# A change to a kernel

A Trainium2 kernel in raw Bass. Each change is traced through the code before it is run; then its result is given, and at the end why.

## The inputs

From the reference program:

~~~python
D_MODEL = 1024
BATCH = 1
SEQ = 256
DEPTH = 2
EXPAND = 2
MIX_W = EXPAND * D_MODEL
A_W = MIX_W // 2
B_W = MIX_W - A_W
POOL_WINDOWS = (2, 4, 8, 16)
POOL_GROUPS = len(POOL_WINDOWS)
POOL_CH = A_W // POOL_GROUPS
CONV_K = 31
IN0_W = A_W + 2 * B_W + MIX_W
HEAD_DIM = 64
N_HEADS = D_MODEL // HEAD_DIM
ATT_W = N_HEADS * HEAD_DIM
IN1_W = 4 * ATT_W
MOBA_BLOCK = 256
MOBA_TOPK = 3
Q_CHUNK = 32
N_EVEN = (DEPTH + 1) // 2
N_ODD = DEPTH // 2
EPS = 1e-6
kernel_name = "hybrid_pool_conformer_moba_block"
_drawn_inputs = setup_inputs
def setup_inputs(seed: int = 0) -> dict:
    key = jax.random.key(seed)
    ks = jax.random.split(key, 20)
    f32 = jnp.float32
    nrm = lambda k, shape, scale: jax.random.normal(k, shape, f32) * scale
    return {
        "x": nrm(ks[0], (BATCH, SEQ, D_MODEL), 1.0),
        "norm0_g": 1.0 + nrm(ks[1], (N_EVEN, D_MODEL), 0.05),
        "w_in0": nrm(ks[2], (N_EVEN, D_MODEL, IN0_W), D_MODEL ** -0.5),
        "pool_w": nrm(ks[3], (N_EVEN, POOL_GROUPS, POOL_CH, POOL_CH), POOL_CH ** -0.5),
        "pool_scale": 1.0 + nrm(ks[4], (N_EVEN, A_W), 0.1),
        "conv_w": nrm(ks[5], (N_EVEN, CONV_K, B_W), CONV_K ** -0.5),
        "conv_b": nrm(ks[6], (N_EVEN, B_W), 0.02),
        "cnorm_g": 1.0 + nrm(ks[7], (N_EVEN, B_W), 0.05),
        "cnorm_b": nrm(ks[8], (N_EVEN, B_W), 0.02),
        "w_out0": nrm(ks[9], (N_EVEN, MIX_W, D_MODEL), 0.5 * MIX_W ** -0.5),
        "norm1_g": 1.0 + nrm(ks[10], (N_ODD, D_MODEL), 0.05),
        "w_in1": nrm(ks[11], (N_ODD, D_MODEL, IN1_W), D_MODEL ** -0.5),
        "q_norm_g": 1.0 + nrm(ks[12], (N_ODD, HEAD_DIM), 0.05),
        "k_norm_g": 1.0 + nrm(ks[13], (N_ODD, HEAD_DIM), 0.05),
        "w_out1": nrm(ks[14], (N_ODD, ATT_W, D_MODEL), 0.5 * ATT_W ** -0.5),
    }
def setup_inputs(seed=0):
    import zlib
    import numpy as np
    out = dict(_drawn_inputs(seed))
    spreads = {}
    factors = {'norm0_g': 3.293,
     'pool_scale': 3.115,
     'conv_b': 8.0,
     'cnorm_g': 7.703,
     'cnorm_b': 8.0,
     'norm1_g': 6.1,
     'q_norm_g': 8.0,
     'k_norm_g': 8.0}
    for name, (base, spread) in spreads.items():
        noise = np.random.default_rng([zlib.crc32(name.encode()), seed]).standard_normal(out[name].shape)
        drawn = base * np.exp(spread * noise) if base else spread * noise
        out[name] = __import__('jax').numpy.asarray(drawn.astype(out[name].dtype))
    for name, factor in factors.items():
        out[name] = (out[name] * factor).astype(out[name].dtype)
    return out
~~~

## The kernel

This version passes the check below. Parts that the changes do not touch are left out, as marked.

~~~python
from contextlib import ExitStack
import concourse.bass as bass
from concourse import mybir
F32 = mybir.dt.float32
F32R = mybir.dt.float32r
ALU = mybir.AluOpType
ACT = mybir.ActivationFunctionType
AX_X = mybir.AxisListType.X
P = 128
S = 256
D = 1024
KD = D // P
TT = S // P
HEADS, DH = 16, 64
TAPS = 31
PAD = TAPS - 1
EPS = 1e-6
UNIT = 2048
UC = UNIT // KD
WINDOWS = (2, 4, 8, 16)
APAD = 16
FAR = 1.0e30
BG = [2 * i for i in range(4)]
BV = [2 * i + 1 for i in range(4)]
A = [8 + g for g in range(4)]
ZB = [12 + i for i in range(4)]
PW = 16
ZA = [17 + i for i in range(4)]
# ... lines 29 to 43 stand in the diff
NV = CW + KD * TAPS
IC = 0
DIST = IC + 4 * 15
IDN = DIST + 384
QSC = IDN + P
NC = QSC + KD
# ... lines 50 to 65 stand in the diff
BUILD = range(2, 8)
PER_BUILD = 6
LEAD = 6
PRODUCTS = 4
LAST_PRODUCT = ZA[0] - 1
def conv_order():
    first = [(g, k) for g in (0, 2) for k in range(1, TAPS)]
    second = [(g, k) for g in (1, 3) for k in range(1, TAPS)]
# ... lines 74 to 77 left out
def conv_plan():
    plan, last, used, count, rest = {}, {}, [], 0, conv_order()
    for n in range(BV[1], OA[0] + 1):
        plan[n] = []
        budget = LONG_SLOT if n in (A[2] + 1, ZB[0] + 1) else SLOT
        while rest and (budget > 0 or n == OA[0]):
            g, k = rest[0]
            tiles = CONV_GROUPS[g]
            pair = tiles[0] // 2
# ... lines 87 to 105 left out
EARLY = (BG[0], BV[0]), (Z1[0], Z1[1])
def hybrid_trunk(nc, xT, w, vec, const, out):
    with ExitStack() as ctx:
        def sb(name, shape, dt=F32):
            return ctx.enter_context(nc.sbuf_tensor(name, shape, dt))
        def sem(name):
            return ctx.enter_context(nc.semaphore(name))
# ... lines 113 to 126 stand in the diff
        u_lo = sb("u_lo", [P, PAD + S], F32R)
        root = sb("root", [P, S])
        rinv = sb("rinv", [P, S])
        V_ = sb("params", [P, NV])
        C_ = sb("consts", [P, NC])
        ones = sb("ones", [P, P])
        eps = sb("eps", [P, 1])
        primed = sb("primed", [P, 8])
        mhalf = sb("mhalf", [P, 8])
        qscale = sb("qscale", [P, KD])
        ident = C_[:, IDN:IDN + P]
        dist = C_[:, DIST:DIST + 384]
        scratch = sb("scratch", [P, 12800])
        at = 0
        def part(n):
            nonlocal at
            v = scratch[:, at:at + n]
            at += n
            return v
# ... lines 146 to 149 left out
        SG = part(2 * S)
        AP = part(2 * (APAD + S)).rearrange("p (c t) -> p c t", c=2)
        W1 = part(2 * (APAD + S)).rearrange("p (c t) -> p c t", c=2)
        W2 = part(2 * (APAD + S)).rearrange("p (c t) -> p c t", c=2)
        FX = part(2 * 15).rearrange("p (c t) -> p c t", c=2)
        assert at <= 12800
        PR = SZ[:, 0:KD, :]
# ... lines 157 to 166 stand in the diff
        pT = part(2 * 384).rearrange("p (b c) -> p b c", b=2)
        oz = part(2 * S).rearrange("p (b c) -> p b c", b=2)
        ss = part(2 * 8).rearrange("p (b c) -> p b c", b=2)
        sr = part(2 * 8).rearrange("p (b c) -> p b c", b=2)
        si = part(2 * 8).rearrange("p (b c) -> p b c", b=2)
        nmax = part(2 * 2).rearrange("p (b c) -> p b c", b=2)
        den = part(2 * 2).rearrange("p (b c) -> p b c", b=2)
        rden = part(2 * 2).rearrange("p (b c) -> p b c", b=2)
        assert at <= 12800
        bank = [ctx.enter_context(nc.psum_tensor(f"bank{i}", [P, 512], F32)) for i in range(8)]
        TR, SC, PV = bank[4], (bank[5], bank[6]), bank[7]
        x_in = [sem(f"x_in{i}") for i in range(2)]
        vec_in, const_in, stored = sem("vec_in"), sem("const_in"), sem("stored")
        raw_in = [sem(f"raw_in{i}") for i in range(RAW)]
        ones_set, pads_set, qs_set = sem("ones_set"), sem("pads_set"), sem("qs_set")
        hi_cut, lo_cut = sem("hi_cut"), sem("lo_cut")
        unit_done = sem("unit_done")
# ... lines 184 to 199 left out
        sz1_ready = sem("sz1_ready")
        qk_sq, qk_ss, qk_sr, qk_si, qk_normed = (
            sem("qk_sq"), sem("qk_ss"), sem("qk_sr"), sem("qk_si"), sem("qk_normed"))
        qk_turned, qk_out, v_out = sem("qk_turned"), sem("qk_out"), sem("v_out")
        scored, neg_ready, exped, rden_ready, prob_ready = (
            sem("scored"), sem("neg_ready"), sem("exped"), sem("rden_ready"), sem("prob_ready"))
        p_turned, p_out, pv_done, oz_ready, ozhi_ready, ozlo_ready = (
            sem("p_turned"), sem("p_out"), sem("pv_done"), sem("oz_ready"), sem("ozhi_ready"), sem("ozlo_ready"))
        block = ctx.enter_context(nc.Block())
        def diagonals(k):
            pair = (ya_hi, ya_lo) if k < CONV_CUT else (yb_hi, yb_lo)
            c, a = (k % CONV_CUT) // 2, P * (k % 2)
            return [t[:, c, a:a + P] for t in pair]
        def column(c, n=1):
            return V_[:, c:c + n]
        def halves(t, slot, half):
            return t[:, slot, half * (UNIT // 2):(half + 1) * (UNIT // 2)]
        @block.sync
        def _(sp):
            for i in range(2):
                sp.dma_start(X[:, 4 * i:4 * i + 4, :], xT[:, 4 * i:4 * i + 4, :]).then_inc(x_in[i], 16)
            for n in range(NU):
                m = n - RAW
                if m >= 0:
                    if m in NATIVE:
# ... lines 225 to 231 stand in the diff
                sp.wait_ge(x_updated, 4 + m + 1)
                sp.dma_start(out[:, 2 * m:2 * m + 2, :], X[:, 2 * m:2 * m + 2, :]).then_inc(stored, 16)
            sp.wait_ge(stored, 64)
        @block.gpsimd
        def _(pool):
            nc.gpsimd.memset(ones[:, :], 1.0 / D).then_inc(ones_set, 1)
# ... lines 238 to 246 left out
            for r in range(8):
                pool.wait_ge(qk_ss, r + 1)
                nc.gpsimd.tensor_scalar(sr[:, r % 2, :], ss[:, r % 2, :], EPS, None, ALU.add).then_inc(qk_sr, 1)
                pool.wait_ge(qk_sr, r + 1)
                nc.gpsimd.tensor_tensor(si[:, r % 2, :], sr[:, r % 2, :], mhalf[:, :], ALU.pow).then_inc(qk_si, 1)
        @block.scalar
        def _(act):
# ... lines 254 to 265 stand in the diff
                act.wait_ge(rms_sum, n)
                nc.scalar.activation(root[:, :], source[:, 0:S], ACT.Sqrt, bias=eps[:, 0:1]).then_inc(root_ready, 1)
            primings = 0
            def prime(func):
                nonlocal primings
                nc.scalar.activation(primed[:, primings:primings + 1], eps[:, :], func)
                primings += 1
            def high_h(step, m):
                act.wait_ge(h_ready, 4 * step + m + 1)
                to = h_hi if step % 2 else ya_hi
                nc.scalar.copy(to[:, 2 * m:2 * m + 2, :], H[:, 2 * m:2 * m + 2, :]).then_inc(hhi_ready, 1)
# ... lines 277 to 289 left out
            nc.scalar.copy(taps_hi[:, :], column(CW + TAPS * CONV_PE, TAPS)).then_inc(taps_cut, 1)
# ... lines 291 to 297 left out
            def build_diagonals(first, last):
                for k in range(first, min(last, TAPS)):
                    for part, t in zip(diagonals(k), (taps_hi, taps_lo)):
                        nc.scalar.mul(part, ident, t[:, k:k + 1].bitcast(F32)).then_inc(diag_ready, 1)
            for n in range(1, OA[0] + 1):
                if n + 2 != CUTS[2]:
                    cut_hi(n + 2)
                if n in BUILD:
                    if n == BUILD[0]:
                        act.wait_ge(taps_cut, 2)
                        act.wait_ge(const_in, 16)
                        act.wait_ge(unit_done, BV[0] + 1)
# ... lines 310 to 312 left out
                if n - 1 in ZA:
                    i = n - 1 - ZA[0]
                    if OA[i] not in NATIVE:
                        act.wait_ge(ya_ready, i + 1)
                        nc.scalar.copy(ya_hi[:, 2 * i:2 * i + 2, :], SZ[:, 2 * i:2 * i + 2, :]).then_inc(yahi_ready, 1)
                if n in ZB:
# ... lines 319 to 322 left out
                    nc.scalar.copy(yb_hi[:, 2 * g:2 * g + 2, :], YP[:, 2 * g:2 * g + 2, :]).then_inc(phi_ready, 1)
                for tiles, k, product, _, _ in CONV_PLAN.get(n, ()):
                    if product is None:
                        continue
                    if product >= PRODUCTS:
                        act.wait_ge(tap, PRODUCT_USED[product - PRODUCTS])
# ... lines 329 to 332 left out
                if n in BG:
                    i = n // 2
                    act.wait_ge(unit_done, n + 1)
                    if i >= 1:
                        act.wait_ge(u_ready, i)
                    nc.scalar.activation(SG[:, :], bank[n % 4][:, :], ACT.Sigmoid).then_inc(sig_ready, 1)
                if n in BG[1:] or n == A[0]:
                    for c in (n - 2, n - 1):
                        if c == n - 2:
                            act.wait_ge(u_ready, n // 2)
                        if c == CONV_PE:
                            nc.scalar.copy(u_hi[:, :], U[:, c, :]).then_inc(uhi_ready, 1)
                        else:
                            nc.scalar.activation(V[:, c, :], U[:, c, 0:S], ACT.Identity, bias=column(CB + c),
                                                 scale=column(CW + TAPS * c)).then_inc(first_tap, 1)
                if n in A:
                    g = n - A[0]
                    act.wait_ge(unit_done, n + 1)
# ... lines 351 to 354 left out
                    nc.scalar.copy(AP[:, :, APAD:APAD + S],
                                   bank[n % 4][:, :].rearrange("p (c t) -> p c t", c=2)).then_inc(a_ready, 1)
                if n in ZB or n in ZA:
                    i = n - ZB[0] if n in ZB else n - ZA[0]
                    c = (KD if n in ZB else 0) + 2 * i
                    act.wait_ge(unit_done, n + 1)
                    nc.scalar.activation(SZ[:, c:c + 2, :], bank[n % 4][:, :].rearrange("p (c t) -> p c t", c=2),
                                         ACT.Silu).then_inc(sz_ready, 1)
                if n == ZB[1]:
                    act.wait_ge(conv_done, 2)
                    nc.scalar.activation(V[:, CONV_PE, :], bank[5][:, 0:S], ACT.Identity,
                                         bias=column(CB + CONV_PE)).then_inc(conv_out, 1)
                if n == PW:
                    act.wait_ge(unit_done, n + 1)
                    act.wait_ge(plo_ready, 4)
                    for e in range(KD):
                        nc.scalar.mul(YP[:, e, :], bank[4 + e // 2][:, S * (e % 2):S * (e % 2) + S],
                                      column(PS + e)).then_inc(yp_ready, 1)
# ... lines 373 to 381 left out
            for m in range(5):
                for c in (2 * m, 2 * m + 1) if m < 4 else ():
                    act.wait_ge(normed, m + 1)
                    nc.scalar.activation(V[:, c, :], V[:, c, :], ACT.Silu, bias=column(CBETA + c),
                                         scale=column(CG + c)).then_inc(swished, 1)
                if m >= 1 and OB[m - 1] not in NATIVE:
                    act.wait_ge(yb_ready, m)
                    nc.scalar.copy(yb_hi[:, 2 * m - 2:2 * m, :], SZ[:, KD + 2 * m - 2:KD + 2 * m, :]).then_inc(ybhi_ready, 1)
# ... lines 390 to 402 left out
            def head_exp(h):
                for t, (a, b) in enumerate(((0, 128), (128, 384))):
                    act.wait_ge(neg_ready, 2 * h + t + 1)
                    if h >= 2 and t == 0:
                        act.wait_ge(p_turned, h - 1)
                    nc.scalar.activation(prob[:, h % 2, a:b], neg[:, h % 2, a:b], ACT.Exp, scale=-1.0,
                                         bias=nmax[:, h % 2, t:t + 1],
                                         accum_out=den[:, h % 2, t:t + 1]).then_inc(exped, 1)
            def head_turn_out(h):
                act.wait_ge(p_turned, h + 1)
                if h >= 2:
                    act.wait_ge(pv_done, h - 1)
                nc.scalar.copy(pT[:, h % 2, :], TR[:, 0:384]).then_inc(p_out, 1)
# ... lines 416 to 434 stand in the diff
                to = SZ1[:, 2 * i:2 * i + 2, :]
                if n in EARLY[1]:
                    late_gate(1, i, to, ACT.Silu, sz1_ready)
                else:
# ... lines 439 to 485 stand in the diff
                if n >= NU or n in NATIVE:
                    return
# ... lines 488 to 495 stand in the diff
                last.then_inc(h_ready, 1)
            def low_h(step, m):
                dve.wait_ge(hhi_ready, 4 * step + m + 1)
                hi, lo = (h_hi, h_lo) if step % 2 else (ya_hi, ya_lo)
                nc.vector.tensor_tensor(lo[:, 2 * m:2 * m + 2, :], H[:, 2 * m:2 * m + 2, :],
                                        hi[:, 2 * m:2 * m + 2, :].bitcast(F32), ALU.subtract).then_inc(hlo_ready, 1)
# ... lines 502 to 519 left out
            def over_rms(layer):
                if layer == 0:
                    dve.wait_ge(unit_done, BG[0] + 1)
# ... lines 523 to 529 left out
            def scale_late(layer, i, dst):
                n = EARLY[layer][i]
                dve.wait_ge(unit_done, n + 1)
                nc.vector.tensor_tensor(dst, bank[n % 4][:, :].rearrange("p (c t) -> p c t", c=2),
                                        rinv[:, :].unsqueeze(1).to_broadcast([P, 2, S]), ALU.mult).then_inc(late, 1)
# ... lines 535 to 545 left out
            nc.vector.tensor_tensor(taps_lo[:, :], column(CW + TAPS * CONV_PE, TAPS), taps_hi[:, :].bitcast(F32),
                                    ALU.subtract).then_inc(taps_cut, 1)
# ... lines 548 to 551 left out
            def window_sums(g):
                width = WINDOWS[g]
                dve.wait_ge(a_ready, g + 1)
                src = AP
                count = sum(lv + 2 for lv in range(g))
                for lv in range(g + 1):
# ... lines 558 to 562 left out
                    nc.vector.tensor_tensor(dst[:, :, lo:APAD + S], src[:, :, lo:APAD + S],
                                            src[:, :, lo - shift:APAD + S - shift], ALU.add).then_inc(win, 1)
                    src = dst
# ... lines 566 to 572 left out
                nc.vector.tensor_tensor(FX[:, :, 0:F], src[:, :, APAD:APAD + F], inv, ALU.mult).then_inc(win, 1)
                dve.wait_ge(win, count + g + 2)
                nc.vector.tensor_tensor(YP[:, 2 * g:2 * g + 2, 0:F], FX[:, :, 0:F], AP[:, :, APAD:APAD + F],
                                        ALU.subtract).then_inc(pooled, 1)
# ... lines 577 to 599 left out
            for n in range(1, OA[0] + 1):
# ... lines 601 to 634 left out
                if m in ZA and OA[i] not in NATIVE:
                    dve.wait_ge(yahi_ready, pairs_cut(OA, i + 1))
                    nc.vector.tensor_tensor(ya_lo[:, 2 * i:2 * i + 2, :], SZ[:, 2 * i:2 * i + 2, :],
                                            ya_hi[:, 2 * i:2 * i + 2, :].bitcast(F32), ALU.subtract).then_inc(yalo_ready, 1)
# ... lines 639 to 642 left out
            def normalise(m):
                nc.vector.tensor_tensor(V[:, 2 * m:2 * m + 2, :], V[:, 2 * m:2 * m + 2, :],
                                        rinv[:, :].unsqueeze(1).to_broadcast([P, 2, S]), ALU.mult).then_inc(normed, 1)
# ... lines 646 to 649 left out
            def low_yb(m):
                if OB[m] in NATIVE:
                    return
                dve.wait_ge(ybhi_ready, pairs_cut(OB, m + 1))
                nc.vector.tensor_tensor(yb_lo[:, 2 * m:2 * m + 2, :], SZ[:, KD + 2 * m:KD + 2 * m + 2, :],
                                        yb_hi[:, 2 * m:2 * m + 2, :].bitcast(F32), ALU.subtract).then_inc(yblo_ready, 1)
# ... lines 656 to 671 left out
            def residual(m, layer):
                if m < 3:
                    dve.wait_ge(bank_closed, 3 * layer + m + 1)
                else:
                    dve.wait_ge(unit_done, (Z1[0], NU)[layer])
# ... lines 677 to 693 left out
            def head_bias(h):
                slope = 2.0 ** (-8.0 * (h + 1) / HEADS)
                dve.wait_ge(scored, h + 1)
                if h >= 2:
                    dve.wait_ge(exped, 2 * h - 2)
                for t, (a, b) in enumerate(((0, 128), (128, 384))):
                    nc.vector.tensor_tensor_reduce(neg[:, h % 2, a:b], dist[:, a:b], SC[h % 2][:, a:b], slope, 3.0e38,
                                                   ALU.add, ALU.min,
                                                   nmax[:, h % 2, t:t + 1]).then_inc(neg_ready, 1)
            def head_scale(h):
                dve.wait_ge(exped, 2 * h + 2)
                nc.vector.reciprocal(rden[:, h % 2, :], den[:, h % 2, :]).then_inc(rden_ready, 1)
                dve.wait_ge(rden_ready, h + 1)
                for t, (a, b) in enumerate(((0, 128), (128, 384))):
                    nc.vector.tensor_scalar(prob[:, h % 2, a:b], prob[:, h % 2, a:b], rden[:, h % 2, t:t + 1], None,
                                            ALU.mult).then_inc(prob_ready, 1)
            def heads_gate(pair):
                dve.wait_ge(pv_done, 2 * pair + 2)
                if pair >= 2:
                    dve.wait_ge(ozlo_ready, pair - 1)
                    dve.wait_ge(ozhi_ready, pair - 1)
                if pair == 0:
                    dve.wait_ge(sz1_ready, 4)
                nc.vector.tensor_tensor(oz[:, pair % 2, :], PV[:, 0:S], SZ1[:, pair, :], ALU.mult).then_inc(oz_ready, 1)
            def heads_lo(pair):
# ... lines 719 to 774 stand in the diff
        def _(pe):
            def product(dst, stationary, moving, start, stop):
                (wh, wl), (ah, al) = stationary, moving
                nc.tensor.matmul(dst, wh, ah, start=start, stop=False, skip_group_check=True)
                nc.tensor.matmul(dst, wh, al, start=False, stop=False, skip_group_check=True)
                return nc.tensor.matmul(dst, wl, ah, start=False, stop=stop, skip_group_check=True)
            def arrived(n, half):
                if n in NATIVE:
                    if half == 0:
                        pe.wait_ge(raw_in[n % RAW], 16 * (n // RAW + 1))
# ... lines 785 to 791 stand in the diff
                    arrived(n, k // 4)
                if h_wait == 0 and n in NATIVE:
                    if k % 2 == 0:
                        pe.wait_ge(h_ready, k // 2 + 1)
                elif h_wait is not None and k % 2 == 0:
                    pe.wait_ge(hlo_ready, 4 * h_wait + k // 2 + 1)
                hi, lo = (ya_hi, ya_lo) if n in EARLY[0] + EARLY[1] else (h_hi, h_lo)
                for c in range(2):
                    a = k * UC + c * P
                    wr, wp = piece(n, a, a + P)
                    dst = bank[n % 4][:, c * S:c * S + S]
                    start, stop = k == 0 and c == 0, k == KD - 1
                    if n in NATIVE:
                        last = nc.tensor.matmul(dst, wr, H[:, k, :], start=start, stop=stop, skip_group_check=True)
                    else:
# ... lines 807 to 820 stand in the diff
                a = kt * D + m * P
                wr, wp = piece(n, a, a + P)
                y_hi, y_lo = y
                dst = bank[acc + m // 2][:, S * (m % 2):S * (m % 2) + S]
                if n in NATIVE:
                    return nc.tensor.matmul(dst, wr, SZ[:, (KD if n in OB else 0) + tile, :],
# ... lines 827 to 880 left out
            last.then_inc(unit_done, 1)
# ... lines 882 to 897 left out
            for i, n in enumerate(OA):
# ... lines 899 to 908 left out
                last.then_inc(unit_done, 1)
# ... lines 910 to 912 left out
            for i in range(2):
# ... lines 914 to 916 left out
                else:
                    pe.wait_ge(yblo_ready, pairs_cut(OB, i + 1))
# ... lines 919 to 922 left out
                last.then_inc(unit_done, 1)
            def closing(units, y, first_tile, acc, ready):
# ... lines 925 to 928 left out
                for m in range(KD):
                    for u, n in enumerate(units):
                        for kt in range(2):
                            last = out_product(n, kt, m, y, first_tile + 2 * u + kt, acc, False, u == len(units) - 1 and kt == 1)
                        if m == KD - 1 and u == 0 and len(units) == 2:
                            last.then_inc(unit_done, 1)
                    if m % 2 == 1 and m < KD - 1:
                        last.then_inc(bank_closed, 1)
                last.then_inc(unit_done, 1)
            closing(OB[2:], (yb_hi, yb_lo), 4, 4, (yblo_ready, pairs_cut(OB, 4)))
            for n in Z1:
                if n % 4 == 0:
                    pe.wait_ge(root_ready, 3)
                for k in range(KD):
                    channel_step(n, k, {Z1[0]: 2, Z1[2]: 3}.get(n))
                    if n == Z1[0] and k == 1:
# ... lines 945 to 972 stand in the diff
                turn_bank_free()
                for i, (a, b) in enumerate(((0, 0), (128, 128), (256, 256))):
                    last = nc.tensor.transpose(TR[:, a:a + P], prob[:, h % 2, b:b + P], ident)
# ... lines 976 to 1023 stand in the diff
                    pe.wait_ge(ozlo_ready, 2 * i + kt + 1)
# ... lines 1025 to 1040 stand in the diff
            for m in range(KD):
                out_product(O1[3], 0, m, (ya_hi, ya_lo), 6, 0, False, False)
            pe.wait_ge(ozlo_ready, 8)
            arrived(O1[3], 1)
            for m in range(KD):
                last = out_product(O1[3], 1, m, (ya_hi, ya_lo), 7, 0, False, True)
                if m % 2 == 1:
                    last.then_inc(bank_closed if m < KD - 1 else unit_done, 1)
def kernel(x, norm0_g, w_in0, pool_w, pool_scale, conv_w, conv_b, cnorm_g, cnorm_b, w_out0,
# ... lines 1050 to 1080 left out
    scale = -DH ** -0.5 * 2.0 ** (8.0 * (heads + 1) / HEADS)
# ... lines 1082 to 1094 left out
~~~

## The check

Each version is built for the chip and then run in the instruction-level simulator with its race detector on. The run must end, and the outputs must be finite and agree with the reference within bounds. A version can fail by a data race, a semaphore race, a deadlock, NaN or inf, wrong values, a read of memory that it has not written, or a refusal by the build. The simulator fills memory that was never written with NaN and refuses most reads of bytes that still belong to an earlier tile. The race detector takes semaphore waits and drains, with what follows from them, as order. Queue order serves between TensorE's matmuls and transposes, except in the row-tile case below; on another engine it does not order a compute instruction's write after an earlier compute instruction's read, whatever the distance. It also counts as data races, when nothing orders them, two engines on one PSUM bank and 32-partition quadrant, reads included; two matmuls from different row tiles of one tiling mode into one bank and quadrant; and two Pool instructions in which different Q7 cores both read or both write the same 16 partitions, the cores being counted from each operand's start partition. A wait on an engine's compute instruction covers its earlier compute instructions. Most reads of SBUF or PSUM bytes last written under another tensor's name are refused, padding included.

## Change 1, to the kernel above

~~~diff
--- before.py
+++ after.py
@@ -29,15 +29,16 @@
 OA = [21 + i for i in range(4)]
 OB = [25 + i for i in range(4)]
 Z1 = [29 + i for i in range(4)]
-KU = [33 + 3 * j for j in range(4)]
-QU = [34 + 3 * j for j in range(4)]
-VU = [35 + 3 * j for j in range(4)]
+KU = [33, 39]
+QU = [35, 41]
+VU = [37, 43]
+PAIRS = [33 + 2 * i for i in range(6)]
 O1 = [45 + i for i in range(4)]
 NU = 49
 NATIVE = frozenset((0, 5, 7, 9, 11, 13, 15, 17, 21, 22, 25))
 WARM = 20
 RAW = 4
-CUT = 3
+CUT = 4
 G0, PS, CB, CG, CBETA, G1 = (8 * i for i in range(6))
 GQ, GK = 48, 49
 CW = 50
@@ -50,16 +51,32 @@
 def cut_index(n):
     return sum(1 for m in range(n) if m not in NATIVE)
 CUTS = [n for n in range(NU) if n not in NATIVE]
+def stored_at(n):
+    if not PAIRS[0] <= n < O1[0]:
+        return n
+    pair, second = divmod(n - PAIRS[0], 2)
+    octet, kind = divmod(pair, 3)
+    return PAIRS[0] + 3 * (2 * octet + second) + kind
+def cut_slot(n):
+    return cut_index(n) % 3 if n < Z1[0] else (n - Z1[0]) % 4
+def released(n):
+    return n + 1 if n < PAIRS[0] or n >= O1[0] else PAIRS[(n - PAIRS[0]) // 2] + 2
+def slot_free(n):
+    if n == Z1[3]:
+        return released(OB[3])
+    before = [m for m in CUTS if m < n and cut_slot(m) == cut_slot(n)]
+    return released(before[-1]) if before else None
 def pairs_cut(units, i):
     return sum(1 for n in units[:i] if n not in NATIVE)
-STEPS = 24
-CUT_HI_AT, CUT_LO_AT = 2, 5
-SUM_AT, NORM_AT = 0, 4
-KT_AT, QT_AT = 15, STEPS + 1
-def head_steps(j):
-    gap, to_turn, to_values, first = (6, 7, 10, 4) if j < 3 else (4, 6, 9, 3)
-    scores = [gap * i + first for i in range(4)]
+STEPS = 48
+CUT_HI_AT, CUT_LO_AT = (3, 9), (5, 11)
+SUM_AT, NORM_AT = (0, 1), (5, 8)
+KT_AT, QT_AT = (26, 32), (STEPS - 6, STEPS - 3)
+def head_steps(octet):
+    gap, to_turn, to_values, first = (4, 7, 10, 3) if octet == 0 else (3, 6, 9, 11)
+    scores = [gap * i + first + octet * VAL_STEP for i in range(8)]
     return scores, [s + to_turn for s in scores], [s + to_values for s in scores]
+VAL_STEP = 32
 CONV_GROUPS = ((0, 1), (2, 3), (4, 5), (6,))
 CONV_PE = 7
 CONV_CUT = 16
@@ -113,14 +130,13 @@
         raw = sb("raw", [P, RAW, UNIT])
         w_hi = sb("w_hi", [P, CUT, UNIT], F32R)
         w_lo = sb("w_lo", [P, CUT, UNIT], F32R)
+        yb_hi, yb_lo = [w[:, CUT - 1, :].rearrange("p (c t) -> p c t", c=KD) for w in (w_hi, w_lo)]
         X = sb("X", [P, KD, S])
         H = sb("H", [P, KD, S])
         h_hi = sb("h_hi", [P, KD, S], F32R)
         h_lo = sb("h_lo", [P, KD, S], F32R)
         ya_hi = sb("ya_hi", [P, KD, S], F32R)
         ya_lo = sb("ya_lo", [P, KD, S], F32R)
-        yb_hi = sb("yb_hi", [P, KD, S], F32R)
-        yb_lo = sb("yb_lo", [P, KD, S], F32R)
         taps_hi = sb("taps_hi", [P, TAPS], F32R)
         taps_lo = sb("taps_lo", [P, TAPS], F32R)
         u_hi = sb("u_hi", [P, PAD + S], F32R)
@@ -157,10 +173,10 @@
         SQ = YP
         at = 0
         SZ1 = part(KD * S).rearrange("p (c t) -> p c t", c=KD)
-        qT = part(4 * S).rearrange("p (b c t) -> p b c t", b=2, c=2)
-        kT = part(4 * S).rearrange("p (b c t) -> p b c t", b=2, c=2)
-        vv = part(4 * S).rearrange("p (b t c) -> p b t c", b=2, t=2)
-        qn = part(4 * S).rearrange("p (b t c) -> p b t c", b=2, t=2)
+        qT = part(8 * S).rearrange("p (b c t) -> p b c t", b=2, c=4)
+        kT = part(8 * S).rearrange("p (b c t) -> p b c t", b=2, c=4)
+        vv = part(8 * S).rearrange("p (b t c) -> p b t c", b=2, t=2)
+        qn = part(4 * S).rearrange("p (t c) -> p t c", t=2)
         sq1 = part(2 * S)
         neg = part(2 * 384).rearrange("p (b c) -> p b c", b=2)
         prob = part(2 * 384).rearrange("p (b c) -> p b c", b=2)
@@ -225,7 +241,7 @@
                         sp.wait_ge(unit_done, m + 1)
                     else:
                         sp.wait_ge(lo_cut, 2 * cut_index(m) + 2)
-                sp.dma_start(raw[:, n % RAW, :], w[n, :, :]).then_inc(raw_in[n % RAW], 16)
+                sp.dma_start(raw[:, n % RAW, :], w[stored_at(n), :, :]).then_inc(raw_in[n % RAW], 16)
                 if n == 3:
                     sp.dma_start(C_[:, :], const).then_inc(const_in, 16)
             for m in range(4):
@@ -254,12 +270,11 @@
             def cut_hi(n):
                 if n >= NU or n in NATIVE:
                     return
-                s = cut_index(n)
                 act.wait_ge(raw_in[n % RAW], 16 * (n // RAW + 1))
-                if s >= CUT:
-                    act.wait_ge(unit_done, CUTS[s - CUT] + 1)
+                if slot_free(n):
+                    act.wait_ge(unit_done, slot_free(n))
                 for half in range(2):
-                    nc.scalar.copy(halves(w_hi, s % CUT, half), halves(raw, n % RAW, half)).then_inc(hi_cut, 1)
+                    nc.scalar.copy(halves(w_hi, cut_slot(n), half), halves(raw, n % RAW, half)).then_inc(hi_cut, 1)
             def square(group, m, source):
                 nc.scalar.activation(SQ[:, 2 * m:2 * m + 2, :], source[:, 2 * m:2 * m + 2, :], ACT.Square).then_inc(sq_ready, 1)
             def take_root(source, n):
@@ -416,19 +431,17 @@
             def heads_hi(pair):
                 act.wait_ge(oz_ready, pair + 1)
                 nc.scalar.copy(ya_hi[:, pair, :], oz[:, pair % 2, :]).then_inc(ozhi_ready, 1)
-            def attention_step(j, s):
-                for quad, at in ((j - 1, s + STEPS), (j, s)):
-                    if not 0 <= quad < 4:
-                        continue
-                    scores, turns, values = head_steps(quad)
-                    for i in range(4):
-                        if at == scores[i] + 1:
-                            head_exp(4 * quad + i)
-                        if at == turns[i]:
-                            head_turn_out(4 * quad + i)
-                    for i in (1, 3):
-                        if at == values[i] + 2:
-                            heads_hi(2 * quad + i // 2)
+            def attention_step(s):
+                for octet in range(2):
+                    scores, turns, values = head_steps(octet)
+                    for i in range(8):
+                        if s == scores[i] + 1:
+                            head_exp(8 * octet + i)
+                        if s == turns[i]:
+                            head_turn_out(8 * octet + i)
+                    for i in (1, 3, 5, 7):
+                        if s == values[i] + 2:
+                            heads_hi(4 * octet + i // 2)
             for i, n in enumerate(Z1):
                 if i > 1:
                     cut_hi(n + 2)
@@ -439,47 +452,49 @@
                     act.wait_ge(unit_done, n + 1)
                     nc.scalar.activation(to, bank[n % 4][:, :].rearrange("p (c t) -> p c t", c=2),
                                          ACT.Silu).then_inc(sz1_ready, 1)
-            def qk_squares(n, j, isq):
-                r = 2 * j + isq
-                act.wait_ge(unit_done, n + 1)
-                if r >= 1:
-                    act.wait_ge(qk_ss, r)
-                nc.scalar.activation(sq1[:, :], bank[n % 4][:, :], ACT.Square, scale=DH ** -0.5).then_inc(qk_sq, 1)
-            def qk_turn_out(j, isq):
-                r = 2 * j + isq
-                act.wait_ge(qk_turned, r + 1)
+            def qk_squares(n, octet, isq):
+                for t in range(TT):
+                    r = 4 * octet + 2 * isq + t
+                    act.wait_ge(unit_done, n + t + 1)
+                    if r >= 1:
+                        act.wait_ge(qk_ss, r)
+                    nc.scalar.activation(sq1[:, :], bank[(n + t) % 4][:, :], ACT.Square,
+                                         scale=DH ** -0.5).then_inc(qk_sq, 1)
+            def qk_turn_out(octet, isq, half):
+                act.wait_ge(qk_turned, 4 * octet + 2 * isq + half + 1)
                 if isq:
                     act.wait_ge(qs_set, 1)
-                for c in range(2):
-                    nc.scalar.mul((qT if isq else kT)[:, j % 2, c, :], TR[:, c * S:c * S + S],
-                                  qscale[:, 2 * j + c:2 * j + c + 1] if isq else column(GK)).then_inc(qk_out, 1)
-            for j in range(4):
-                for u, n in enumerate((KU[j], QU[j], VU[j])):
-                    for step in range(8):
-                        s = 8 * u + step
-                        if j and s == QT_AT - STEPS:
-                            qk_turn_out(j - 1, 1)
-                        attention_step(j - 1, s)
-                        if step == CUT_HI_AT:
-                            cut_hi(n + 2)
-                        if s == KT_AT:
-                            qk_turn_out(j, 0)
+                for c in (2 * half, 2 * half + 1):
+                    a = 4 * octet + c
+                    nc.scalar.mul((qT if isq else kT)[:, octet, c, :], TR[:, (c % 2) * S:(c % 2) * S + S],
+                                  qscale[:, a:a + 1] if isq else column(GK)).then_inc(qk_out, 1)
+            def value_out(octet):
+                n = VU[octet]
+                for t in range(TT):
+                    act.wait_ge(unit_done, n + t + 1)
+                    nc.scalar.copy(vv[:, octet, t, :], bank[(n + t) % 4][:, :]).then_inc(v_out, 1)
+            for octet in range(2):
+                for u, n in enumerate((KU[octet], QU[octet], VU[octet])):
+                    for i in range(16):
+                        s = 16 * u + i
+                        attention_step(s + STEPS * (octet - 1))
+                        for half in range(2):
+                            if i == CUT_HI_AT[half]:
+                                cut_hi(n + 2 + half)
+                            if s == KT_AT[half]:
+                                qk_turn_out(octet, 0, half)
+                            if s == QT_AT[half]:
+                                qk_turn_out(octet, 1, half)
                     if u < 2:
-                        qk_squares(n, j, u)
+                        qk_squares(n, octet, u)
                     else:
-                        act.wait_ge(unit_done, n + 1)
-                        if j >= 2:
-                            act.wait_ge(pv_done, 4 * (j - 1))
-                        nc.scalar.copy(vv[:, j % 2, :, :], bank[n % 4][:, :].rearrange("p (t c) -> p t c", t=2)
-                                       ).then_inc(v_out, 1)
-            for s in range(STEPS + 12):
-                if s == QT_AT - STEPS:
-                    qk_turn_out(3, 1)
-                attention_step(3 + s // STEPS, s % STEPS)
-                if s == 2:
-                    cut_hi(O1[0] + 2)
-                if s == 10:
-                    cut_hi(O1[0] + 3)
+                        value_out(octet)
+            for s in range(STEPS, STEPS + 40):
+                attention_step(s)
+                if s == STEPS + 2:
+                    cut_hi(O1[2])
+                if s == STEPS + 6:
+                    cut_hi(O1[3])
         @block.vector
         def _(dve):
             def cut_lo(n, parts=(0, 1)):
@@ -488,8 +503,8 @@
                 s = cut_index(n)
                 for half in parts:
                     dve.wait_ge(hi_cut, 2 * s + half + 1)
-                    nc.vector.tensor_tensor(halves(w_lo, s % CUT, half), halves(raw, n % RAW, half),
-                                            halves(w_hi, s % CUT, half).bitcast(F32), ALU.subtract).then_inc(lo_cut, 1)
+                    nc.vector.tensor_tensor(halves(w_lo, cut_slot(n), half), halves(raw, n % RAW, half),
+                                            halves(w_hi, cut_slot(n), half).bitcast(F32), ALU.subtract).then_inc(lo_cut, 1)
             def gained(layer, m):
                 for c in (2 * m, 2 * m + 1):
                     last = nc.vector.tensor_scalar(H[:, c, :], X[:, c, :], column((G0, G1)[layer] + c), None, ALU.mult)
@@ -719,56 +734,54 @@
                 dve.wait_ge(ozhi_ready, pair + 1)
                 nc.vector.tensor_tensor(ya_lo[:, pair, :], oz[:, pair % 2, :], ya_hi[:, pair, :].bitcast(F32),
                                         ALU.subtract).then_inc(ozlo_ready, 1)
-            def attention_step(j, s):
-                for quad, at in ((j - 1, s + STEPS), (j, s)):
-                    if not 0 <= quad < 4:
-                        continue
-                    scores, turns, values = head_steps(quad)
-                    for i in range(4):
-                        if at == scores[i]:
-                            head_bias(4 * quad + i)
-                        if at == scores[i] + 3:
-                            head_scale(4 * quad + i)
-                    for i in (1, 3):
-                        if at == values[i] + 1:
-                            heads_gate(2 * quad + i // 2)
-                        if at == values[i] + 3:
-                            heads_lo(2 * quad + i // 2)
+            def attention_step(s):
+                for octet in range(2):
+                    scores, turns, values = head_steps(octet)
+                    for i in range(8):
+                        if s == scores[i]:
+                            head_bias(8 * octet + i)
+                        if s == scores[i] + 3:
+                            head_scale(8 * octet + i)
+                    for i in (1, 3, 5, 7):
+                        if s == values[i] + 1:
+                            heads_gate(4 * octet + i // 2)
+                        if s == values[i] + 3:
+                            heads_lo(4 * octet + i // 2)
             for i, n in enumerate(Z1):
                 if i > 1:
                     cut_lo(n + 2)
                 if n in EARLY[1]:
                     scale_late(1, i, SZ1[:, 2 * i:2 * i + 2, :])
-            def qk_sums(j, isq):
-                r = 2 * j + isq
+            def qk_sums(r):
                 dve.wait_ge(qk_sq, r + 1)
-                nc.vector.tensor_reduce(ss[:, isq, :], sq1[:, :].rearrange("p (h d) -> p h d", d=DH),
+                nc.vector.tensor_reduce(ss[:, r % 2, :], sq1[:, :].rearrange("p (h d) -> p h d", d=DH),
                                         AX_X, ALU.add).then_inc(qk_ss, 1)
-            def qk_norm(n, j, isq):
-                r = 2 * j + isq
-                src = bank[n % 4][:, :].rearrange("p (h d) -> p h d", d=DH)
+            def qk_norm(n, r):
+                t = r % 2
+                src = bank[(n + t) % 4][:, :].rearrange("p (h d) -> p h d", d=DH)
                 dve.wait_ge(qk_si, r + 1)
-                if r >= 2:
-                    dve.wait_ge(qk_turned, r - 1)
-                nc.vector.tensor_tensor(qn[:, isq, :, :].rearrange("p t (h d) -> p (t h) d", d=DH), src,
-                                        si[:, isq, :].unsqueeze(2).to_broadcast([P, 8, DH]),
+                if r >= 2 and t == 0:
+                    dve.wait_ge(qk_turned, r)
+                nc.vector.tensor_tensor(qn[:, t, :].rearrange("p (h d) -> p h d", d=DH), src,
+                                        si[:, t, :].unsqueeze(2).to_broadcast([P, 8, DH]),
                                         ALU.mult).then_inc(qk_normed, 1)
-            for j in range(4):
-                for u, n in enumerate((KU[j], QU[j], VU[j])):
-                    for step in range(8):
-                        attention_step(j - 1, 8 * u + step)
-                        if step == SUM_AT and u > 0:
-                            qk_sums(j, u - 1)
-                        if step == NORM_AT and u > 0:
-                            qk_norm(n - 1, j, u - 1)
-                        if step == CUT_LO_AT:
-                            cut_lo(n + 2)
-            for s in range(STEPS + 12):
-                attention_step(3 + s // STEPS, s % STEPS)
-                if s == 2:
-                    cut_lo(O1[0] + 2)
-                if s == 10:
-                    cut_lo(O1[0] + 3)
+            for octet in range(2):
+                for u, n in enumerate((KU[octet], QU[octet], VU[octet])):
+                    for i in range(16):
+                        attention_step(16 * u + i + STEPS * (octet - 1))
+                        for half in range(2):
+                            if u and i == SUM_AT[half]:
+                                qk_sums(4 * octet + 2 * (u - 1) + half)
+                            if u and i == NORM_AT[half]:
+                                qk_norm(n - 2, 4 * octet + 2 * (u - 1) + half)
+                            if i == CUT_LO_AT[half]:
+                                cut_lo(n + 2 + half)
+            for s in range(STEPS, STEPS + 40):
+                attention_step(s)
+                if s == STEPS + 2:
+                    cut_lo(O1[2])
+                if s == STEPS + 6:
+                    cut_lo(O1[3])
             for m in range(4):
                 residual(m, 1)
         @block.tensor
@@ -785,7 +798,7 @@
                 else:
                     pe.wait_ge(lo_cut, 2 * cut_index(n) + half + 1)
             def piece(n, a, b):
-                s = cut_index(n) % CUT
+                s = cut_slot(n)
                 return raw[:, n % RAW, a:b], (w_hi[:, s, a:b], w_lo[:, s, a:b])
             def channel_step(n, k, h_wait=None):
                 if k % 4 == 0:
@@ -807,14 +820,15 @@
                         last = product(dst, wp, (hi[:, k, :], lo[:, k, :]), start, stop)
                 if k == KD - 1:
                     last.then_inc(unit_done, 1)
-            def token_step(n, k):
-                if k % 4 == 0:
+            def token_step(n, k, t):
+                if k % 4 == 0 and t == 0:
                     arrived(n, k // 4)
-                _, (wh, wl) = piece(n, k * UC, (k + 1) * UC)
-                for t in range(TT):
-                    ah, al = h_hi[:, k, t * P:t * P + P], h_lo[:, k, t * P:t * P + P]
-                    last = product(bank[n % 4][:, t * UC:t * UC + UC], (ah, al), (wh, wl),
-                                   k == 0 and t == 0, k == KD - 1)
+                    arrived(n + 1, k // 4)
+                s = cut_slot(n)
+                wh, wl = [w[:, s:s + 2, k * UC:(k + 1) * UC] for w in (w_hi, w_lo)]
+                ah, al = h_hi[:, k, t * P:t * P + P], h_lo[:, k, t * P:t * P + P]
+                last = product(bank[(n + t) % 4][:, :].rearrange("p (b c) -> p b c", b=2), (ah, al), (wh, wl),
+                               k == 0, k == KD - 1)
                 if k == KD - 1:
                     last.then_inc(unit_done, 1)
             def out_product(n, kt, m, y, tile, acc, start, stop):
@@ -945,28 +959,29 @@
                         square_sums(8, (0, 1), bank[0], False)
                     if n == Z1[0] and k == 2:
                         square_sums(0, (6, 7), bank[0], True)
-            def turn_qk(j, isq):
-                pe.wait_ge(qk_normed, 2 * j + isq + 1)
+            def turn_qk(octet, isq, half):
+                r = 4 * octet + 2 * isq
+                pe.wait_ge(qk_normed, r + 2)
                 turn_bank_free()
                 for c in range(2):
                     for t in range(TT):
-                        last = nc.tensor.transpose(TR[:, c * S + t * P:c * S + t * P + P],
-                                                   qn[:, isq, t, c * P:c * P + P], ident)
+                        a = (2 * half + c) * P
+                        last = nc.tensor.transpose(TR[:, c * S + t * P:c * S + t * P + P], qn[:, t, a:a + P], ident)
                 last.then_inc(qk_turned, 1)
-                turned.append(("qk", 4 * j + 2 * isq + 2))
+                turned.append(("qk", 2 * (r + half + 1)))
             turned = []
             def turn_bank_free():
                 if turned:
                     kind, count = turned[-1]
                     pe.wait_ge(qk_out if kind == "qk" else p_out, count)
             def head_scores(h):
-                j, c, r = h // 4, (h // 2) % 2, DH * (h % 2)
-                pe.wait_ge(qk_out, 4 * j + 4)
+                j, c, r = h // 8, (h // 2) % 4, DH * (h % 2)
+                pe.wait_ge(qk_out, 8 * j + 6 + 2 * (c // 2))
                 if h >= 2:
                     pe.wait_ge(neg_ready, 2 * h - 2)
-                nc.tensor.matmul(SC[h % 2][:, 0:P], qT[r:r + DH, j % 2, c, 0:P], kT[r:r + DH, j % 2, c, 0:P],
+                nc.tensor.matmul(SC[h % 2][:, 0:P], qT[r:r + DH, j, c, 0:P], kT[r:r + DH, j, c, 0:P],
                                  start=True, stop=True, skip_group_check=True)
-                nc.tensor.matmul(SC[h % 2][:, P:P + S], qT[r:r + DH, j % 2, c, P:S], kT[r:r + DH, j % 2, c, :],
+                nc.tensor.matmul(SC[h % 2][:, P:P + S], qT[r:r + DH, j, c, P:S], kT[r:r + DH, j, c, :],
                                  start=False, stop=True, skip_group_check=True).then_inc(scored, 1)
             def head_turn(h):
                 pe.wait_ge(prob_ready, 2 * h + 2)
@@ -976,48 +991,50 @@
                 last.then_inc(p_turned, 1)
                 turned.append(("p", h + 1))
             def head_values(h):
-                j, r = h // 4, DH * (h % 2)
+                j, r = h // 8, DH * (h % 2)
                 pe.wait_ge(p_out, h + 1)
-                pe.wait_ge(v_out, j + 1)
+                pe.wait_ge(v_out, 2 * j + 2)
                 if h % 2 == 0 and h >= 2:
                     pe.wait_ge(oz_ready, h // 2)
-                a = DH * (h % 4)
-                nc.tensor.matmul(PV[r:r + DH, 0:S], vv[:, j % 2, 0, a:a + DH], pT[:, h % 2, 0:S],
+                a = DH * (h % 8)
+                nc.tensor.matmul(PV[r:r + DH, 0:S], vv[:, j, 0, a:a + DH], pT[:, h % 2, 0:S],
                                  start=True, stop=False, skip_group_check=True)
-                nc.tensor.matmul(PV[r:r + DH, P:S], vv[:, j % 2, 1, a:a + DH], pT[:, h % 2, S:S + P],
+                nc.tensor.matmul(PV[r:r + DH, P:S], vv[:, j, 1, a:a + DH], pT[:, h % 2, S:S + P],
                                  start=False, stop=True, skip_group_check=True).then_inc(pv_done, 1)
-            def attention_step(j, s):
-                for quad, at in ((j - 1, s + STEPS), (j, s)):
-                    if not 0 <= quad < 4:
-                        continue
-                    scores, turns, values = head_steps(quad)
-                    for i in range(4):
-                        if at == scores[i]:
-                            head_scores(4 * quad + i)
-                        if at == turns[i]:
-                            head_turn(4 * quad + i)
-                        if at == values[i]:
-                            head_values(4 * quad + i)
+            def attention_step(s):
+                for octet in range(2):
+                    scores, turns, values = head_steps(octet)
+                    for i in range(8):
+                        if s == scores[i]:
+                            head_scores(8 * octet + i)
+                        if s == turns[i]:
+                            head_turn(8 * octet + i)
+                        if s == values[i]:
+                            head_values(8 * octet + i)
+            def pair_banks_free(n, t):
+                m = n - 4
+                if m in Z1:
+                    pe.wait_ge(sz1_ready, m + t - Z1[0] + 1)
+                elif m in VU:
+                    pe.wait_ge(v_out, 2 * VU.index(m) + t + 1)
+                else:
+                    pe.wait_ge(qk_normed, 4 * ((m - KU[0]) // 6) + (m - KU[0]) % 6 + t + 1)
             pe.wait_ge(const_in, 16)
-            for j in range(4):
-                for u, n in enumerate((KU[j], QU[j], VU[j])):
-                    m = n - 4
-                    if m in Z1:
-                        pe.wait_ge(sz1_ready, m - Z1[0] + 1)
-                    elif m in VU:
-                        pe.wait_ge(v_out, VU.index(m) + 1)
-                    else:
-                        pe.wait_ge(qk_normed, 2 * ((m - KU[0]) // 3) + (m - KU[0]) % 3 + 1)
-                    for k in range(KD):
-                        s = 8 * u + k
-                        if s == KT_AT:
-                            turn_qk(j, 0)
-                        if j and s == QT_AT - STEPS:
-                            turn_qk(j - 1, 1)
-                        attention_step(j - 1, s)
-                        token_step(n, k)
+            for octet in range(2):
+                for u, n in enumerate((KU[octet], QU[octet], VU[octet])):
+                    for i in range(16):
+                        s = 16 * u + i
+                        for half in range(2):
+                            if s == KT_AT[half]:
+                                turn_qk(octet, 0, half)
+                            if s == QT_AT[half]:
+                                turn_qk(octet, 1, half)
+                        attention_step(s + STEPS * (octet - 1))
+                        if i < 2:
+                            pair_banks_free(n, i)
+                        token_step(n, i // 2, i % 2)
             pe.wait_ge(qk_normed, 8)
-            s = 0
+            s = STEPS
             for i in range(3):
                 n = O1[i]
                 for kt in range(2):
@@ -1025,16 +1042,14 @@
                     arrived(n, kt)
                     for m in [2, 3, 4, 5, 6, 7, 0, 1]:
                         if m % 2 == 0:
-                            if s == QT_AT - STEPS:
-                                turn_qk(3, 1)
-                            attention_step(3, s)
+                            attention_step(s)
                             s += 1
-                        if i == 0 and kt == 0 and m == 0:
-                            pe.wait_ge(v_out, 4)
+                        if i == 0 and kt == 0 and m in (6, 0):
+                            pe.wait_ge(v_out, 3 if m == 6 else 4)
                         last = out_product(n, kt, m, (ya_hi, ya_lo), 2 * i + kt, 0, i == 0 and kt == 0, False)
                 last.then_inc(unit_done, 1)
-            while s < STEPS + 12:
-                attention_step(4, s % STEPS)
+            while s < STEPS + 40:
+                attention_step(s)
                 s += 1
             pe.wait_ge(ozlo_ready, 7)
             arrived(O1[3], 0)
~~~

### Trace

1. The diff, hunk by hunk.
 - Constants: KU, QU and VU become units taken in pairs (33..44 = K, Q, V of octet 0, then of octet 1). CUT goes from 3 to 4.
 - Helpers: `stored_at`, `cut_slot`, `released`, `slot_free`. Schedule: STEPS 48, `KT_AT = (26, 32)`, `QT_AT = (42, 45)`, new `head_steps`, VAL_STEP 32.
 - SBUF: `yb_hi`/`yb_lo` become views of slot 3 of `w_hi`/`w_lo`. qT, kT, vv grow to 8*S columns; qn becomes one buffer of 2 x 512.
 - SP: DMA source index `stored_at(n)`.
 - ACT: `cut_hi`, `attention_step`, `qk_squares`, `qk_turn_out`, `value_out`, main loop (unit_done, qk_sq, qk_out, v_out).
 - DVE: `cut_lo`, `qk_sums`, `qk_norm`, main loop (qk_ss, qk_normed, lo_cut).
 - PE: `piece`, `token_step` (two banks per pair), `turn_qk`, `head_scores`, `head_values`, `pair_banks_free`, the loops, O1 start (TR = bank 4, banks 0..3).

2. DMA index. n=33 gives pair 0, second 0, so 33; n=34 gives 33+3=36; n=44 gives pair 5, octet 1, kind 2, second 1, so 33+9+2=44. K of the first two quads sat at 33 and 36 in the old numbering, so this matches.

3. Cut slots. Does a pair occupy adjacent slots? 33,34 take 0,1; 35,36 take 2,3; 43,44 take 2,3; `w[:, s:s + 2, ...]` is in range. Slot reuse: n=33 waits `released(29)` = 30; n=37 waits 33+2 = 35, when both token halves of 33/34 are done; n=48 waits `released(44)` = 45. `last.then_inc(unit_done, 1)` fires once for each t, so the count after a pair is n+2, which agrees.

4. The yb alias. Before Z1, `cut_index(n) % 3` keeps weights out of slot 3. n=32 is the first weight there, and `slot_free` returns `released(OB[3])` = 29, the count reached only after `closing(OB[2:], ...)` has read yb. DVE's write follows through `hi_cut`. Ordered.

5. Space. `w_hi` and `w_lo` each gain 8192 bytes per partition and the two yb tensors of 8192 bytes vanish: net zero. Scratch: 2048 + 3*2048 + 1024 + 512 + 3*768 + 512 + 48 + 12 = 12604, under the 12800 of the assert.

6. Token matmul. The moving operand is [P,2,256], 512 columns, into one 2 KiB bank; the Trainium skill's PSUM page limits an output to one bank, so this is legal. Each bank now starts with its own `k == 0`. n=33 uses banks 1 and 2, n=35 banks 3 and 0.
 Bank reuse: n=33 waits sz1_ready 1, 2; n=37 waits qk_normed 1, 2; n=39 waits 3, 4; n=41 waits v_out 1, 2; n=43 waits qk_normed 5, 6. O1 waits qk_normed 8, then v_out 3 for bank 3 at m=6 and v_out 4 for bank 0 at m=0. All agree with who last read each bank.

7. Norm chain, octet 0. ACT squares r=0, then r=1 waits qk_ss 1, which DVE gives at unit pair 35, i=0. DVE norms r=0 at i=5 and r=1 at i=8. PE turns K half 0 at s=26 (i=10) after `qk_normed >= 2`. The second half at s=32 waits qk_out 2, which ACT gives at s=26. Norm r=2 (s=37) waits qk_turned 2, satisfied by the turn at s=32. Q turns at s=42 and 45 wait qk_normed 4. During octet 0 `attention_step` gets -48..-1, and the smallest head step is 3, so no head interleaves. This octet completes.

8. Octet 1: heads now share TR with the K turns. Octet 0's `head_steps` has gap 4, to_turn 7, first 3: scores 3,7,...,31; turns 10,14,18,22,26,30,34,38; values 13..41. In octet 1 the argument is `s + STEPS * 0` = s. Can a head turn and a QK turn fall on one step? `KT_AT[0]` is 26, and 26 is the turn step of head 4 (4*4+10). They coincide.

9. PE at s=26. The loop tests `if s == KT_AT[half]` first: `turn_qk(1, 0, 0)` has r=4 and waits qk_normed 6. Its bank wait is p_out 4, from head 3 at s=22, which ACT has issued. It transposes, increments qk_turned to 5 and appends `("qk", 2*(4+0+1))` = ("qk", 10).
 Then `attention_step(26)` runs `head_turn(4)`: it waits prob_ready 10, then `turn_bank_free()` waits `qk_out >= 10`.

10. Who brings qk_out to 10? Octet 0 gives 8: two for each of the four `qk_turn_out` calls. Counts 9 and 10 come only from ACT's `qk_turn_out(1, 0, 0)`.
 ACT's loop at s=26 runs `attention_step(s + STEPS * (octet - 1))` first and the `KT_AT` test after it. That step contains `if s == turns[i]: head_turn_out(8 * octet + i)`, here head 4, whose first line is `act.wait_ge(p_turned, h + 1)`, that is p_turned 5.

11. Can p_turned reach 5 another way? It is incremented only in `head_turn`, once per head; heads 0..3 give 4 and the fifth is `head_turn(4)`. PE sits before those transposes, waiting for qk_out 10. ACT sits before `qk_turn_out(1, 0, 0)`, waiting for p_turned 5. Both waits stand in their engine's own program order, so neither can be overtaken. The cycle closes.

12. Can PE or ACT stall or race earlier? PE reaches s=26 if head 4 has probabilities. Its score is at s=19, ACT's exp at 20, DVE's scale at 22: all precede. `head_exp(4)` needs p_turned 3 (head 2, s=18), and `head_turn_out(4)`'s predecessor at s=22 needs p_turned 4. DVE's norms of K in octet 1 are at s=21 and 24, with qk_norm(4) waiting qk_turned 4 from the end of octet 0. Nothing blocks before s=26.

13. Remaining places. s=32, 42 and 45 are not head turn steps: octet 0's are 4i+10, up to 38, and octet 1's are 3i+49. `head_scores(8)` at s=43 waits qk_out 14, which ACT's Q half 0 at s=42 would bring. si, sr and ss alternate by r % 2, and the reuse at r+2 follows DVE's norm of r. vv, qT and kT have one buffer per octet, so no reuse arises.

14. Weighing. Slots, alias, banks, storage order and counts agree with their readers. One fault is certain on every schedule: at s=26 of octet 1, PE turns K before head 4 and needs TR emptied between, while ACT serves head 4's TR copy before K's. PE waits on qk_out 10 and ACT on p_turned 5 for ever. SP, DVE and Pool then starve behind them, and the output stores are never reached. No earlier race or unwritten read was found in the printed lines. The forecast is a deadlock.

Verdict before the run: it deadlocks (chance of passing: 3 in 100).

### Result

The version deadlocked.

~~~text
DeadlockException: Deadlock detected!
simulate(): machine quiescent with 21 timeline(s) still parked — deadlock:
  Core 0: PE waits for ACT, ACT waits for PE.
  Core 0: PE is stuck at I-3699 (Matmult, kernel.py:990): qk_out (Sem161) is 8 and must be >= 10. ACT I-754 (Activation, kernel
~~~

## Trying a fix

Steps 9 to 11 found it: PE's wait for `qk_out` 10, held at 8, is `head_turn(4)` behind `turn_qk(1, 0, 0)`; ACT's part of the message is cut. Both engines need one order at step 26; moving PE's turns after its heads matches ACT and shifts nothing else.

~~~diff
--- before.py
+++ after.py
@@ -1025,4 +1025,5 @@
                     for i in range(16):
                         s = 16 * u + i
+                        attention_step(s + STEPS * (octet - 1))
                         for half in range(2):
                             if s == KT_AT[half]:
@@ -1030,5 +1031,4 @@
                             if s == QT_AT[half]:
                                 turn_qk(octet, 1, half)
-                        attention_step(s + STEPS * (octet - 1))
                         if i < 2:
                             pair_banks_free(n, i)
~~~

At step 26 PE now brings `p_turned` to 5 under `qk_out` 8, ACT copies and brings `p_out` to 5, and only then does the K turn follow; head 5 waits `qk_out` 10 at step 30. No PE head work falls on 32, 42 or 45, so their order stands. No buffer changes. The risk is a second fault in the octet 1 tail, which the first run never reached; its printed waits line up. Chance of passing: 88 in 100.

The patched version passed the check.

The run confirms that no deadlock or second fault shows in the simulator; the patched version was not run on a chip. The patch cures the fault: at `s` = 26 PE and ACT both serve head 4 before the K turn. It gives up PE's K-first order there, so that turn waits for head 4's copy out of `TR`; the pairing scheme stays. Calling `qk_turn_out` before ACT's `attention_step` would be another place.

## Why change 1 failed

The rule that decides the case is in the code: each engine meets its waits in program order, so where PE fills `TR` only after ACT has emptied the use before, and ACT empties only what PE has filled, both have to take the uses of `TR` in the same order. Before the change the K turn at 15 met no head turn (11, 17, 23, and 29, seen as 5 in the next quad).

A chip would hang too; the Trainium skill's hang page names unsatisfiable semaphore waits as a cause.

The trace in hindsight. The forecast before the first run was right, and by the real cause. Steps 8 to 11 decided it and hold: the coincidence, PE's order, the count and ACT's reverse order.

The patched version keeps the slot, alias, storage and bank scheme of steps 2 to 6, and step 13's order for the other turns. It passed the simulator, which supports those closings there. That ACT waits on `p_turned` rests on the code, since the message is cut short.

To carry over. When a schedule is retimed so that two kinds of work share one PSUM bank, write out the order in which each engine takes the bank's uses, those that fall on one step included. Where the producer waits for each use to be emptied before it starts the next, and the consumer waits for each to be filled, check that the two orders agree.
